# A change to a kernel

A Trainium2 kernel in Tile. Each change is traced through the code before it is run; then its result is given, and at the end why.

## The inputs

From the reference program:

~~~python
D_MODEL = 2048
BATCH = 1
SEQ = 256
DEPTH = 1
N_HEADS = 16
HEAD_DIM = D_MODEL // N_HEADS
N_KV_GROUPS = 4
CMP_BLOCK = 32
CMP_STRIDE = 16
SLC_BLOCK = 64
N_SELECT = 16
WINDOW = 512
Q_BLOCK = 64
PHI_HIDDEN = HEAD_DIM
FORCE_BONUS = 1.0e4
ROPE_THETA = 10000.0
CONV_DIM = D_MODEL
CONV_WIDTH = 3
D_INNER = D_MODEL
SSD_HEAD_DIM = 64
SSD_HEADS = D_INNER // SSD_HEAD_DIM
SSD_GROUPS = 4
SSD_STATE = 128
SSD_CONV = 4
SSD_CHUNK = 128
D_FF = 4 * D_MODEL
PLE_DIM = 256
N_BRANCHES = 3
EPS = 1e-6
KV_DIM = N_KV_GROUPS * HEAD_DIM
SSD_XBC = D_INNER + 2 * SSD_GROUPS * SSD_STATE
PROJ_WIDTHS = (N_HEADS * HEAD_DIM, KV_DIM, KV_DIM, KV_DIM, KV_DIM, KV_DIM, KV_DIM, N_HEADS * 3,
               CONV_DIM, CONV_DIM, CONV_DIM, D_INNER, SSD_XBC, SSD_HEADS, N_BRANCHES * D_MODEL)
PROJ_TOTAL = sum(PROJ_WIDTHS)
kernel_name = 'hybrid_nsa_shortconv_ssd_block'
~~~

The reference program's inputs, by name, type and shape:

~~~text
x: float32 [1, 256, 2048]
p: float32 [1, 1, 256, 256]
positions: int32 [1, 256]
g_mix: float32 [1, 2048]
w_in: float32 [1, 2048, 22608]
nsa_pe_k: float32 [1, 32, 128]
nsa_pe_v: float32 [1, 32, 128]
phi_k_w1: float32 [1, 4096, 128]
phi_k_b1: float32 [1, 128]
phi_k_w2: float32 [1, 128, 128]
phi_k_b2: float32 [1, 128]
phi_v_w1: float32 [1, 4096, 128]
phi_v_b1: float32 [1, 128]
phi_v_w2: float32 [1, 128, 128]
phi_v_b2: float32 [1, 128]
sconv_w: float32 [1, 3, 2048]
ssd_conv_w: float32 [1, 4, 3072]
ssd_conv_b: float32 [1, 3072]
ssd_dt_bias: float32 [1, 32]
ssd_a_log: float32 [1, 32]
ssd_d: float32 [1, 32]
ssd_norm_g: float32 [1, 2048]
w_o: float32 [1, 2048, 2048]
g_mlp: float32 [1, 2048]
w_up: float32 [1, 2048, 8192]
w_down: float32 [1, 8192, 2048]
g_ple: float32 [1, 2048]
w_ple: float32 [1, 256, 2048]
w_ple_gate: float32 [1, 2048, 2048]
g_final: float32 [2048]
~~~

## The kernel

This version passes the check below. Parts that the changes do not touch are left out, as marked.

~~~python
import numpy as np
import concourse.bacc as _bacc
import concourse.bass as bass
import concourse.tile as _tile
from concourse import mybir
from concourse.bass_utils import run_bass_kernel_spmd
F32 = mybir.dt.float32
R32 = mybir.dt.float32r
I32 = mybir.dt.int32
AF = mybir.ActivationFunctionType
OP = mybir.AluOpType
AX = mybir.AxisListType
D = 2048
T = 256
FF = 8192
EPS = 1e-6
NEG = -1.0e30
SCALE = 128 ** -0.5
C_Q, C_KC, C_VC, C_KS, C_VS, C_KW, C_VW = 0, 2048, 2560, 3072, 3584, 4096, 4608
C_GN, C_CB, C_CC, C_CU, C_Z, C_X = 5120, 5168, 7216, 9264, 11312, 13360
C_B, C_C, C_DT, C_GM = 15408, 15920, 16432, 16464
INV_FREQ = [
# ... lines 23 to 31 left out
TURN = [0.1591796875, -2.4750828742980957e-05, 6.421032594516873e-09,
        -3.943512183468556e-13, 7.35089072945172e-17]
NB4, NT, WIDTH, BUDGET, WARM, XB, LAG, NRAW, LAG2, NW = 10, 12, 4, 1200.0, 14, 1, 2, 6, 2, 4
def _units():
    u = [("kc", 0, C_KC), ("ks", 0, C_KS), ("vs", 0, C_VS), ("kw", 0, C_KW), ("vw", 0, C_VW),
         ("vc", 0, C_VC), ("small", 0, 0), ("B", 0, C_B), ("C", 0, C_C)]
    for j in range(4):
        o = 512 * j
        u += [("g0", j, C_GM + o), ("q", j, C_Q + o), ("x", j, C_X + o), ("z", j, C_Z + o),
              ("g2", j, C_GM + 4096 + o), ("cc", j, C_CC + o), ("cu", j, C_CU + o),
              ("cb", j, C_CB + o), ("g1", j, C_GM + 2048 + o)]
    return u
def _pieces(name):
    if name in ("vc", "g0"):
        return [256] * 8
    return [128] * 2 if name == "small" else [256, 256, 128] * 4 if name in ("B", "C") else [512] * 8
class Stream:
    def __init__(self, nc, tc, pool, specs, depth):
        self.nc, self.tc, self.pool, self.specs, self.depth = nc, tc, pool, specs, depth
        self.raw, self.parts, self.nl, self.nv = {}, {}, 0, 0
    def load(self, upto):
        while self.nl <= min(upto, len(self.specs) - 1):
            r = self.pool.tile([128, 1024], F32, tag="raw", name="raw", bufs=self.depth)
            self.nc.sync.dma_start(r, self.specs[self.nl][0])
            self.raw[self.nl] = r
            self.nl += 1
    def convert(self, upto):
        nc = self.nc
        while self.nv <= min(upto, len(self.specs) - 1):
            n = self.specs[self.nv][1]
            self.load(self.nv + self.depth - 1)
            s = self.raw.pop(self.nv)
            w = self.pool.tile([128, 2, 1024], R32, tag="w", name="w", bufs=NW)
            with self.tc.high_priority(offset=2000):
                nc.scalar.activation(w[:, 0], s, AF.Copy)
                nc.vector.tensor_tensor(w[:, 1], s, w[:, 0].bitcast(F32), OP.subtract)
            self.parts[self.nv] = w.rearrange("p a (k n) -> p a k n", n=n)
            self.nv += 1
    def get(self, i):
        self.convert(i + 1)
        return self.parts.pop(i)
class Side:
    def __init__(self, width):
        self.jobs, self.credit, self.width, self.done = [], 0.0, width, set()
    def push(self, g, name=None, needs=()):
        self.jobs.append((g, name, needs))
    def _step(self, job):
        g, name, needs = job
        if not self.done.issuperset(needs):
            return None
        try:
            return next(g)
        except StopIteration:
            self.jobs.remove(job)
            self.done.add(name)
            return 0
    def run(self, ns):
        self.credit = min(self.credit + ns, 2 * ns)
        for job in self.jobs[:self.width]:
            if self.credit <= 0:
                break
            self.credit -= self._step(job) or 0
    def finish(self, *names):
        while any(not names or n in names for _, n, _ in self.jobs):
            for job in self.jobs[:self.width]:
                self._step(job)
def _kern(tc, xT, xn, pT, pos, wbig, consts, colp, rowp, w2p, normg, gfin, cw, scwr, out):
    nc = tc.nc
    V, S, PE, G = nc.vector, nc.scalar, nc.tensor, nc.gpsimd
    from contextlib import ExitStack
    es = ExitStack()
    pool = lambda name, **k: es.enter_context(tc.tile_pool(name=name, **k))
    cst = pool("cst", bufs=1)
    sb = pool("sb", bufs=1)
    psum = pool("psum", bufs=4, space=bass.MemoryType.PSUM)
    dram = pool("dram", bufs=1, space=bass.MemoryType.DRAM)
    def b4(shape, dt=F32, name="b4"):
        return sb.tile(shape, dt, tag="b4", name=name, bufs=NB4)
    def tt(shape, dt=F32, name="t"):
        return sb.tile(shape, dt, tag="t", name=name, bufs=NT)
    def kv(shape, dt=F32, name="kv"):
        return sb.tile(shape, dt, tag="kv", name=name, bufs=9)
    def sm(shape, dt=F32, name="sm"):
        return sb.tile(shape, dt, tag="sm", name=name, bufs=16)
    def acc(shape=(128, 512)):
        return psum.tile(list(shape), F32, tag="acc", name="acc", bufs=4)
    def halves(tag):
        return [psum.tile([128, 2, T], F32, tag=tag, name="half", bufs=4) for _ in range(4)]
    def ps(shape=(128, 512)):
        return psum.tile(list(shape), F32, tag="s", name="s", bufs=4)
    def split(h, lo, src, scale=None):
        if scale is None:
            S.activation(h, src, AF.Copy)
            V.tensor_tensor(lo, src, h.bitcast(F32), OP.subtract)
        else:
            S.activation(h, src, AF.Copy, scale=scale)
            V.scalar_tensor_tensor(lo, src, scale, h.bitcast(F32), op0=OP.mult, op1=OP.subtract)
    def mm3(o, a, b, start, stop):
        (ah, al), (bh, bl) = a, b
        PE.matmul(o, ah, bh, start=start, stop=False)
        PE.matmul(o, ah, bl, start=False, stop=False)
        PE.matmul(o, al, bh, start=False, stop=stop)
    def bc(ap, shape):
        return ap.to_broadcast(list(shape))
    def rowbc(t, off, n):
        return bass.AP(tensor=t.tensor, offset=t.offset + off, ap=[[0, 128], [1, n]])
    def sl(i, n=128):
        return slice(n * i, n * i + n)
    units = _units()
    npiece = wbig.shape[0]
    widths = [w for name, _, _ in units for w in _pieces(name)]
    widths += [512] * (npiece - len(widths))
    ws = Stream(nc, tc, sb, [(wbig[i], widths[i]) for i in range(npiece)], NRAW)
    side = Side(WIDTH)
    cur = [0]
    def both():
        cur[0] += 1
        return ws.get(cur[0] - 1)
    def piece():
        w = both()
        return w[:, 0], w[:, 1]
    zero = tt([128, 512], name="zero")
    V.memset(zero, 0.0)
    zr = tt([128, 512], R32, name="zr")
    S.activation(zr, zero, AF.Copy)
    wu = ps()
    for i in range(WARM):
        PE.matmul(wu, zr[:, 0:128], zr, start=True, stop=True)
    kb = cst.tile([128, 512], F32, name="kb")
    col = cst.tile([128, 155], F32, name="col")
    row = cst.tile([128, 224], F32, name="row")
    posi = cst.tile([128, 2], I32, name="posi")
    xw = tt([128, 2, 128], name="w2raw")
    nc.sync.dma_start(col, colp)
    xr, xb = [], []
    for c in range(4):
        r = b4([128, 4, T], name="xr")
        for h in range(2 if c == 0 else 1):
            q = slice(2 * h, 2 * h + 2) if c == 0 else slice(0, 4)
            nc.sync.dma_start(r[:, q], xT[:, 4 * c + q.start:4 * c + q.stop, :])
            if c == 0:
                ws.load(h)
        xr.append(r)
        if c == 1:
            ws.load(3)
        if c == 2:
            ws.load(4)
        if c == 1:
            nc.sync.dma_start(posi, pos)
            nc.sync.dma_start(kb, consts)
        if c == 2:
            nc.sync.dma_start(row, rowbc(rowp, 0, 224))
            nc.sync.dma_start(xw, w2p)
    def load_xb(c):
        n = len(xb)
        if n < 4 and (n or c >= XB):
            xb.append(kv([128, 2, 512], name="xb"))
            nc.sync.dma_start(xb[n], xn[:, :, sl(n, 512)])
    ident, cbias, tri = kb[:, 0:128], kb[:, 128:256], kb[:, 256:384]
    cmpb = kb[:, 384:416].rearrange("p (m n) -> p m n", m=2)
    cmpm = kb[:, 416:448].rearrange("p (m n) -> p m n", m=2)
    inv = kb[:, 448:512]
    g_mix, g_mlp, g_ple = col[:, 0:16], col[:, 16:32], col[:, 32:48]
    pe_k, pe_v = col[:, 48:80], col[:, 80:112]
    b1k, b1v, b2k = col[:, 112:113], col[:, 113:114], col[:, 114:115]
    cwb = col[:, 115:155].rearrange("p (s a) -> p s a", a=5)
    dtb, alog, dsk, b2v = row[:, 0:32], row[:, 32:64], row[:, 64:96], row[:, 96:224]
    def aT(name):
        return sb.tile([128, 4, 2, T], R32, tag="aT", name=name, bufs=4)
    def part(a, i, kk, q):
        return a[i][:, kk, q] if isinstance(a, tuple) else a[:, kk, i, q]
    hT = []
    for c in range(4):
        a = aT("hT")
        h, lo = a[:, :, 0], a[:, :, 1]
        for k in range(4):
            split(h[:, k], lo[:, k], xr[c][:, k], scale=g_mix[:, 4 * c + k:4 * c + k + 1])
            if c == 0 and k % 2:
                ws.convert(k // 2)
        hT.append(a)
    def rsqrt(dst, ss, n, count):
        v = sm([128, n], name="v")
        V.tensor_scalar(v, ss, 1.0 / count, EPS, op0=OP.mult, op1=OP.add)
        i = sm([128, n], I32, name="i")
        V.tensor_scalar(i, v.bitcast(I32), 1, None, op0=OP.logical_shift_right)
        y = sm([128, n], name="y")
        V.tensor_scalar(y.bitcast(I32), i, -1.0, float(0x5F3759DF), op0=OP.mult, op1=OP.add)
        a = sm([128, n], name="a")
        for k in range(3):
            V.scalar_tensor_tensor(a, y, -0.5, y, op0=OP.mult, op1=OP.mult)
            V.tensor_tensor(a, a, v, OP.mult)
            V.scalar_tensor_tensor(dst if k == 2 else y, a, 1.5, y, op0=OP.add, op1=OP.mult)
    def sumsq(parts, src, m, i):
        scr = tt([128, 512], name="scr")
        S.activation(scr, src, AF.Square, accum_out=parts[:, m, i:i + 1])
    rs = cst.tile([128, 2], F32, name="rs")
    ssp = cst.tile([128, 2, 4], F32, name="ssp")
    trir = cst.tile([128, 128], R32, name="trir")
    cosT = cst.tile([128, 2, 64], F32, name="cosT")
    sinT = cst.tile([128, 2, 2, 64], F32, name="sinT")
    posf = cst.tile([128, 2], F32, name="posf")
    expa = cst.tile([128, 32], F32, name="expa")
    def rstd_job():
        for n in range(4):
            while len(xb) <= n:
                yield None
            for m in range(2):
                sumsq(ssp, xb[n][:, m], m, n)
            yield 600
        ss = cst.tile([128, 2], F32, name="ss")
        V.tensor_reduce(ss, ssp, axis=AX.X, op=OP.add)
        rsqrt(rs, ss, 2, D)
        yield 1000
    def lag(n=0):
        for _ in range(LAG + n):
            yield None
    def rope_tables():
        V.tensor_copy(posf, posi)
        ang = tt([128, 128], name="ang")
        for m in range(2):
            V.tensor_scalar(ang[:, sl(m, 64)], inv, posf[:, m:m + 1], None, op0=OP.mult)
        ah = tt([128, 128], R32, name="ah")
        al = tt([128, 128], name="al")
        S.activation(ah, ang, AF.Copy)
        V.tensor_tensor(al, ang, ah.bitcast(F32), OP.subtract)
        yield 600
        terms = [(1, 3), (0, 4), (1, 2), (0, 3), (1, 1), (0, 2), (1, 0), (0, 1), (0, 0)]
        s = tt([128, 128], name="s")
        def frac(dst, src):
            i = tt([128, 128], I32, name="i")
            f = tt([128, 128], name="f")
            V.tensor_copy(i, src)
            V.tensor_copy(f, i)
            V.tensor_tensor(dst, src, f, OP.subtract)
        for n, (a, d) in enumerate(terms):
            p = tt([128, 128], name="p")
# ... lines 268 to 282 left out
        V.tensor_scalar(c, c, -1.0, 0.25, op0=OP.mult, op1=OP.add)
        tp = 2.0 * float(np.pi)
        S.activation(sinT[:, :, 1], s2, AF.Sin, scale=tp)
        S.activation(sinT[:, :, 0], s2, AF.Sin, scale=-tp)
        S.activation(cosT, c.rearrange("p (m i) -> p m i", m=2), AF.Sin, scale=tp)
        S.activation(expa, alog, AF.Exp)
        S.activation(trir, tri, AF.Copy)
        yield 1500
    scr, scu = {}, {}
    for j in range(4):
        scr[j] = dram.tile([259, 512], F32, name="scrx%d" % j)
        G.dma_start(scr[j][0:3, :], zero[0:3, :])
        scu[j] = dram.tile([258, 512], F32, name="scru%d" % j)
        G.dma_start(scu[j][0:2, :], zero[0:2, :])
    acsd = dram.tile([32, 2, 128], F32, name="acsd")
    kT = [kv([128, 2, 528], R32, name="kT") for _ in range(4)]
    vv = {(b, m): kv([128, 2, 512], R32, name="vv") for b in range(2) for m in range(2)}
    K_AT = {(0, 1): 0, (0, 0): 128, (1, 0): 272, (1, 1): 400}
    vcg = cst.tile([128, 4, 128], R32, name="vcg")
    pc = cst.tile([128, 2, 4, 3, 32], F32, name="pc")
    cbm = cst.tile([128, 2, 4, 128], F32, name="cbm")
    ct1 = cst.tile([128, 2, 512], R32, name="ct1")
    b0 = cst.tile([128, 2, 512], R32, name="b0")
    gt = cst.tile([128, 2, 48], F32, name="gt")
    dtt = cst.tile([128, 2, 32], F32, name="dtt")
    acs = cst.tile([128, 2, 32], F32, name="acs")
    ea = cst.tile([128, 2, 32], F32, name="ea")
    G.memset(pc, 0.0)
    w2h = cst.tile([128, 2, 128], R32, name="w2h")
    w2l = cst.tile([128, 2, 128], R32, name="w2l")
    hN = []
    def norm_job():
        ones = tt([128, 128], R32, name="ones")
        S.activation(ones, ident, AF.Copy, scale=0.0, bias=1.0)
        dg = tt([128, 2, 128], name="dg")
        for m in range(2):
            V.tensor_scalar(dg[:, m], ident, rs[:, m:m + 1], None, op0=OP.mult)
        dh, dl = tt([128, 256], R32, name="dh"), tt([128, 256], R32, name="dl")
        split(dh, dl, dg.rearrange("p m t -> p (m t)"))
        yield 900
        yield from lag()
        p = ps([128, 256])
        PE.matmul(p, ones, dh, start=True, stop=False)
        PE.matmul(p, ones, dl, start=False, stop=True)
        rb = tt([128, 256], name="rb")
        S.activation(rb, p, AF.Copy)
        yield 300
        for c in range(4):
# ... lines 331 to 334 left out
    def renorm():
        for c in range(4):
            a = aT("hN")
            split(a[:, :, 0], a[:, :, 1], xr[c])
            hN.append(a)
    def rope(dst, src, m):
        t = tt([128, 4, 2, 64], name="rt")
        V.tensor_tensor(dst, src, bc(cosT[:, m, None, None, :], [128, 4, 2, 64]), OP.mult)
        for h in range(2):
            V.tensor_tensor(t[:, :, h], src[:, :, 1 - h], bc(sinT[:, m, h, None, :], [128, 4, 64]), OP.mult)
        V.tensor_tensor(dst, dst, t, OP.add)
    def rview(ap):
        return ap.rearrange("p (h a i) -> p h a i", h=4, a=2)
    def transpose4(src):
        p = ps()
        for g in range(4):
            PE.transpose(p[:, sl(g)], src[:, sl(g)], ident)
        return p
    cT = {}
    def k_job(ev, br):
        if br == 2:
            cT[0] = b4([128, 4, T], name="cT")
        rr = []
        for m in range(2):
# ... lines 359 to 363 left out
        for m in range(2):
# ... lines 365 to 367 left out
            else:
                o = K_AT[br, m]
                for g in range(4):
                    split(kT[g][:, 0, o:o + 128], kT[g][:, 1, o:o + 128], p[:, sl(g)])
            yield 900
    def conv_x(j, dst):
        steps = [(hf, m) for hf in range(2) for m in range(2)]
        taps, src = {}, {}
        def load(n):
            hf, m = steps[n]
            if m == 0:
                w, bias = b4([128, 4, 256], name="cw"), tt([128, 256], name="cbias")
                off = (2 * j + hf) * 1280
                G.dma_start(w, rowbc(cw, off, 1024).rearrange("p (a c) -> p a c", a=4))
                G.dma_start(bias, rowbc(cw, off + 1024, 256))
                taps[hf] = w, bias
            src[n] = b4([128, 4, 256], name="cv")
            s = scr[j]
            nc.sync.dma_start(src[n], bass.AP(tensor=s.tensor, offset=s.offset + 128 * m * 512 + 256 * hf,
                                              ap=[[512, 128], [512, 4], [1, 256]]))
# ... lines 388 to 403 left out
    def conv_t(dst, accs, w):
        for s in range(4):
            u, d = accs[:, s], dst[:, s]
            V.tensor_scalar(d, u, w[:, s, 3:4], w[:, s, 4:5], op0=OP.mult, op1=OP.add)
            for i in range(1, 4):
                V.scalar_tensor_tensor(d[:, i:], u[:, :T - i], w[:, s, 3 - i:4 - i], d[:, i:],
                                       op0=OP.mult, op1=OP.add)
# ... lines 411 to 437 left out
    def dt_job(ev):
# ... lines 439 to 447 left out
        n = [128, 64]
        a, e, z, z2, s = (sm(n, name=q) for q in ("a", "e", "z", "z2", "s"))
        V.scalar_tensor_tensor(a, x, -1.0, x, op0=OP.mult, op1=OP.max)
        S.activation(e, a, AF.Exp, scale=-1.0)
        V.tensor_scalar(z, e, 2.0, None, op0=OP.add)
        V.reciprocal(z, z)
# ... lines 454 to 458 left out
        V.scalar_tensor_tensor(s, s, 1.0, z, op0=OP.add, op1=OP.mult)
        V.tensor_scalar(a, x, 0.0, None, op0=OP.max)
        V.scalar_tensor_tensor(f(dtt), s, 2.0, a, op0=OP.mult, op1=OP.add)
        da = sm([128, 2, 32], name="da")
        V.scalar_tensor_tensor(da, dtt, -1.0, bc(expa[:, None, :], [128, 2, 32]), op0=OP.mult, op1=OP.mult)
        dh, dl = sm([128, 64], R32, name="dh"), sm([128, 64], R32, name="dl")
        split(dh, dl, f(da))
        yield 3000
        yield from lag(LAG2)
        p = ps()
        PE.matmul(p[:, 0:64], trir, dh, start=True, stop=False)
        PE.matmul(p[:, 0:64], trir, dl, start=False, stop=True)
        V.tensor_copy(f(acs), p[:, 0:64])
        S.activation(ea, acs, AF.Exp)
        yield 300
        yield from lag(LAG2)
        p = ps()
        o = tt([128, 2, 128], name="acsT")
        for m in range(2):
            PE.transpose(p[0:32, sl(m)], acs[:, m], ident)
        V.tensor_copy(o[0:32], p[0:32, 0:256].rearrange("p (m l) -> p m l", m=2))
        G.dma_start(acsd, o[0:32])
        yield 300
    blk = {}
    def blk_job(which):
        pe = (pe_k, pe_v)[which]
        v = cT[which].rearrange("p g (n s) -> p g n s", s=16)
        for c in range(4):
            a, sh = (v[:, :, 0:15], 8 * c) if c < 2 else (v[:, :, 1:16], 8 * c - 16)
            b = tt([128, 8, 60], name="blk")
            for g in range(4):
                V.tensor_tensor(b[:, :, sl(g, 15)].rearrange("p j n -> p n j"), a[:, g, :, sh:sh + 8],
                                bc(pe[:, None, sl(c, 8)], [128, 15, 8]), OP.add)
            s = b4([128, 8, 2, 64], R32, name="blks")
            G.memset(s.bitcast(F32), 0.0)
            split(s[:, :, 0, 0:60], s[:, :, 1, 0:60], b)
            blk[which, c] = s
            yield 1500
    hp = {}
    def phi_piece(which, c):
        w = both()
        if c == 0:
            hp[which] = ps([128, 2, 128])
        s = blk.pop((which, c))
        for k in range(8):
            st = s[:, k].rearrange("p a n -> p (a n)")
            PE.matmul(hp[which], st, w[:, :, k], start=c == 0 and k == 0, stop=c == 3 and k == 7)
    def phi_job(which):
        q = tt([128, 2, 128], name="hq")
        S.activation(q, hp.pop(which), AF.Copy)
        yield 300
        yield from lag(LAG2)
        p = ps([128, 2, 2, 64])
        for i in range(2):
            PE.transpose(p[:, i].rearrange("p a n -> p (a n)"), q[:, i], ident)
        s = tt([128, 64], name="hs")
        V.tensor_reduce(s, p.rearrange("p a b n -> p n (a b)"), axis=AX.X, op=OP.add)
        h = tt([128, 4, 15], name="hid")
        S.activation(h, s[:, 0:60].rearrange("p (g n) -> p g n", g=4), AF.Silu, bias=(b1k, b1v)[which])
        if which == 0:
            hh, hl = tt([128, 60], R32, name="hh"), tt([128, 60], R32, name="hl")
            split(hh, hl, h.rearrange("p g n -> p (g n)"))
            yield 600
            yield from lag(LAG2)
            p = ps([128, 60])
            mm3(p, (w2h[:, 0], w2l[:, 0]), (hh, hl), True, True)
            k = tt([128, 4, 15], name="kcmp")
            S.activation(k, p.rearrange("p (g n) -> p g n", g=4), AF.Identity, bias=b2k)
            for g in range(4):
                split(kT[g][:, 0, 256:271], kT[g][:, 1, 256:271], k[:, g])
            yield 700
        else:
            hv = b4([128, 2, 4, 4, 32], R32, name="hv")
            G.memset(hv.bitcast(F32), 0.0)
            for r in range(4):
                split(hv[:, 0, :, r, 0:15], hv[:, 1, :, r, 0:15], h)
            yield 1000
            yield from lag(LAG2)
            p = ps()
            for g in range(4):
                st = [hv[:, i, g].rearrange("p r n -> p (r n)") for i in range(2)]
                mm3(p[:, sl(g)], st, (w2h[:, 1], w2l[:, 1]), True, True)
            vc = tt([128, 4, 128], name="vc")
            V.tensor_tensor(vc, p.rearrange("p (g d) -> p g d", g=4), bc(b2v[:, None, :], [128, 4, 128]), OP.add)
            S.activation(vcg, vc, AF.Copy)
            V.tensor_tensor(vcg[64:96], vc[64:96], vcg[64:96].bitcast(F32), OP.subtract)
            yield 1300
    sig0, sig1, sig2, zs, cbe, mg, have = {}, {}, {}, {}, {}, {}, {}
    def merge(j, dst, a, b):
        m = tuple(sorted(dst))
        o = mg[j][:, :, 128 * m[0]:128 * m[-1] + 128]
        new = [x for x in m if x not in have[j]]
        assert len(new) in (0, len(m))
        have[j].update(m)
        if new and b is None:
            V.tensor_copy(o, a)
        elif new:
            V.tensor_tensor(o, a, b, OP.mult)
        elif b is None:
            V.tensor_tensor(o, o, a, OP.add)
        else:
            for s in range(2):
                t = tt([128, 2, 128 * len(m)], name="mt")
                V.tensor_tensor(t, a[:, 2 * s:2 * s + 2], b[:, 2 * s:2 * s + 2], OP.mult)
                V.tensor_tensor(o[:, 2 * s:2 * s + 2], o[:, 2 * s:2 * s + 2], t, OP.add)
    def merged(j):
        if j not in mg:
            mg[j] = kv([128, 4, T], name="mg")
            have[j] = set()
    def attn_job(j, ev):
# ... lines 569 to 574 left out
        yield from lag()
        for m in range(2):
            p = transpose4(rr[m])
            qh, ql = tt([128, 4, 128], R32, name="qh"), tt([128, 4, 128], R32, name="ql")
            split(qh, ql, p.rearrange("p (h t) -> p h t", h=4))
            qq.append((qh, ql))
            yield 600
        yield from lag()
        k0, k1 = kT[j][:, 0], kT[j][:, 1]
        gates = [gt[:, m, 12 * j:12 * j + 12].rearrange("p (h b) -> p h b", b=3) for m in range(2)]
        cs, pt, ot, npv = {}, {}, {}, {}
        def pv(m, v, p):
            if m not in ot:
                ot[m] = ps()
                npv[m] = 0
            n = npv[m]
            npv[m] += 1
            first, last = n == 0, n == (2 if m == 0 else 4)
            if isinstance(v, tuple):
                mm3(ot[m], v, p, first, last)
            else:
                PE.matmul(ot[m], v, p, start=first, stop=last)
        def scores(m, kind, hs):
            qh, ql = qq[m]
            lo, n = {"b": (128, 272), "s": (0, 272), "w": (272, 256)}[kind]
            p = ps()
            for i, h in enumerate(hs):
                mm3(p[:, n * i:n * i + n], (qh[:, h], ql[:, h]), (k0[:, lo:lo + n], k1[:, lo:lo + n]), True, True)
            return p
        def softmax(m, kind, hs, p, e):
            nr, nk = e.shape[1], e.shape[2]
            mx, su, cf = sm([128, 2], name="mx"), sm([128, 2], name="su"), sm([128, 2], name="cf")
            g = gates[m][:, hs[0]:hs[0] + len(hs), :]
            if kind == "b":
                v = p[:, 0:288].rearrange("p (a k) -> p a k", k=144)[:, :, 0:128]
                d, gg = v, g[:, 0, 1:3]
            elif kind == "s":
                v = p[:, None, 0:256]
                d, gg = v[:, :, 0:128], g[:, 0, 1:2]
            else:
                v = p.rearrange("p (a k) -> p a k", k=256)
                d, gg = v[:, :, 128:256], g[:, :, 2]
            V.tensor_tensor(d, d, bc(cbias[:, None, :], [128, nr, 128]), OP.add)
            if kind != "w":
                c = 128 if kind == "b" else 256
                V.tensor_tensor(cs[m][:, hs[0]], p[:, c:c + 16], cmpb[:, m], OP.add)
            V.tensor_reduce(mx[:, :nr], v, axis=AX.X, op=OP.max)
            V.tensor_scalar(mx[:, :nr], mx[:, :nr], -SCALE, None, op0=OP.mult)
            for r in range(nr):
                S.activation(e[:, r], v[:, r], AF.Exp, bias=mx[:, r:r + 1], scale=SCALE, accum_out=su[:, r:r + 1])
            V.reciprocal(cf[:, :nr], su[:, :nr])
            V.tensor_tensor(cf[:, :nr], cf[:, :nr], gg, OP.mult)
            V.tensor_tensor(e, e, bc(cf[:, :nr, None], [128, nr, nk]), OP.mult)
        def spread(m, kind, u, p):
            if (m, kind) not in pt:
                pt[m, kind] = (b4([128, 2, 4, 128], R32, name="pth"), b4([128, 2, 4, 128], R32, name="ptl"))
            h, lo = (x[:, :, 2 * u:2 * u + 2].rearrange("p a h t -> p h a t") for x in pt[m, kind])
            split(h, lo, p.rearrange("p (h a t) -> p h a t", h=2, a=2))
        def values(m, kind):
            ph, pl = (x.rearrange("p a h t -> p a (h t)") for x in pt.pop((m, kind)))
            for a in range(2):
                b, st = {"b": (a, 0), "s": (0, 1 - a), "w": (1, a)}[kind]
                v = vv[b, st]
                pv(m, (v[:, 0, sl(j)], v[:, 1, sl(j)]), (ph[:, a], pl[:, a]))
        def compressed(m):
            s = cs.pop(m)
            mx, su, cf = sm([128, 4], name="mx"), sm([128, 4], name="su"), sm([128, 4], name="cf")
            V.tensor_reduce(mx, s, axis=AX.X, op=OP.max)
            V.tensor_tensor(s, s, bc(mx[:, :, None], [128, 4, 16]), OP.subtract)
            S.activation(s, s, AF.Exp, scale=SCALE)
            V.tensor_tensor(s, s, bc(cmpm[:, m, None, :], [128, 4, 16]), OP.mult)
            V.tensor_reduce(su, s, axis=AX.X, op=OP.add)
            V.tensor_scalar(su, su, 0.5, None, op0=OP.max)
            V.reciprocal(cf, su)
            V.tensor_tensor(cf, cf, gates[m][:, :, 0], OP.mult)
            V.tensor_tensor(s, s, bc(cf[:, :, None], [128, 4, 16]), OP.mult)
            V.tensor_copy(pc[:, m, :, :, 0:16], bc(s[:, :, None, :], [128, 4, 3, 16]))
        seq = [(0, "b", [h]) for h in range(4)] + [(1, "s", [h]) for h in range(4)]
        seq += [(1, "w", [0, 1]), (1, "w", [2, 3])]
        due, et, step = [], {}, 0
        def at(k, f):
            due.append((step + k, f))
        def turn(m, kind, u, e):
            spread(m, kind, u, transpose4(e))
            if u == 1:
                at(1 + LAG, lambda: values(m, kind))
        def turn_compressed(m):
            x = ps()
            for h in range(4):
                PE.transpose(x[0:96, sl(h)], pc[:, m, h].rearrange("p a n -> p (a n)"), ident)
            w = tt([128, 512], R32, name="pct")
            S.activation(w[0:96], x[0:96], AF.Copy)
            V.tensor_tensor(w[32:64], x[32:64], w[32:64].bitcast(F32), OP.subtract)
            at(1 + LAG, lambda: pv(m, vcg[0:96, j], w[0:96]))
        while step < len(seq) or due:
            now = [f for k, f in due if k <= step]
            due = [(k, f) for k, f in due if k > step]
            cost = 600 * len(now)
            for f in now:
                f()
            for m in list(ot):
                if npv[m] == (3 if m == 0 else 5):
                    merged(j)
                    merge(j, [m], ot.pop(m).rearrange("p (h t) -> p h t", h=4), sig0[j][:, :, sl(m)])
                    cost += 600
            if step < len(seq):
                m, kind, hs = seq[step]
                u = hs[0] // 2
                if m not in cs and kind != "w":
                    cs[m] = sm([128, 4, 16], name="cs")
                if (m, kind, u) not in et:
                    et[m, kind, u] = tt([128, 2, 256] if kind == "w" else [128, 2, 2, 128] if kind == "b"
                                        else [128, 2, 1, 256], name="e")
# ... lines 688 to 690 left out
                if hs[-1] % 2:
                    f = "p a k -> p (a k)" if kind == "w" else "p a b k -> p (a b k)"
                    at(1 + LAG, lambda m=m, kind=kind, u=u, e=e.rearrange(f): turn(m, kind, u, e))
                    if kind != "w" and u == 1:
                        compressed(m)
                        cost += 1000
                        at(1 + LAG, lambda m=m: turn_compressed(m))
            step += 1
            yield cost
    def ssd_job(j):
        xs = b4([128, 2, 512], name="xs")
        yield from conv_x(j, xs)
        ng = tt([128, 512], name="ng")
        G.dma_start(ng, rowbc(normg, 512 * j, 512))
        hd = slice(8 * j, 8 * j + 8)
        v8 = lambda a: a.rearrange("p (h d) -> p h d", h=8)
        g = sl(j)
        sth = stl = None
        for m in range(2):
# ... lines 710 to 715 left out
            xdt = tt([128, 512], name="xdt")
            V.tensor_tensor(v8(xdt), v8(xs[:, m]), bc(dtt[:, m, hd, None], [128, 8, 64]), OP.mult)
            xhl = []
            for hf in range(2):
                x = tt([128, 4, 2, 64], R32, name="xhl")
                split(x[:, :, 0], x[:, :, 1], xdt[:, sl(hf, 256)].rearrange("p (h d) -> p h d", h=4))
                xhl.append(x)
            dte = sm([128, 8], name="dte") if m == 0 else None
            y = tt([128, 512], name="y")
            V.tensor_tensor(v8(y), v8(xs[:, m]), bc(dsk[:, hd, None], [128, 8, 64]), OP.mult)
            yield 1900
            yds = []
            for hf in range(2):
                e = es_[hf]
                h0 = 8 * j + 4 * hf
                for h in range(4):
                    V.tensor_scalar(e[:, h], e[:, h], acs[:, m, h0 + h:h0 + h + 1], 0.0,
                                    op0=OP.subtract, op1=OP.min)
                S.activation(e, e, AF.Exp)
                if m == 0:
                    V.tensor_copy(dte[:, sl(hf, 4)], e[:, :, 127])
                V.tensor_tensor(e, e, bc(cbm[:, m, j, None, :], [128, 4, 128]), OP.mult)
                mh, ml = tt([128, 4, 128], R32, name="mh"), tt([128, 4, 128], R32, name="ml")
                split(mh, ml, e)
                yield 1800
                yield from lag()
                yd = ps([128, 4, 2, 64])
                for h in range(4):
                    PE.matmul(yd[:, h].rearrange("p a d -> p (a d)"), mh[:, h],
                              xhl[hf][:, h].rearrange("p a d -> p (a d)"), start=True, stop=False)
                    PE.matmul(yd[:, h, 0], ml[:, h], xhl[hf][:, h, 0], start=False, stop=True)
                yv = y[:, sl(hf, 256)].rearrange("p (h d) -> p h d", h=4)
                for a in range(2):
                    V.tensor_tensor(yv, yv, yd[:, :, a], OP.add)
                yield 700
            if m == 0:
                V.tensor_tensor(v8(xdt), v8(xdt), bc(dte[:, :, None], [128, 8, 64]), OP.mult)
                dh, dl = tt([128, 512], R32, name="dh"), tt([128, 512], R32, name="dl")
                split(dh, dl, xdt)
# ... lines 755 to 782 left out
    def sconv_job(j, u):
# ... lines 784 to 812 left out
        for m in range(2):
# ... lines 814 to 820 left out
            yield 600
    def unit(kind, lhs, accs, before=None, after=None, apart=False):
        for c in range(4):
            if before is not None:
# ... lines 825 to 854 left out
    def half_units(name, dst, after=None):
# ... lines 856 to 874 left out
    def join(dst, u, a):
        S.activation(u, a[:, 1], AF.Copy)
        V.tensor_tensor(dst, a[:, 0], u, OP.add)
    def evac(accs, func, scale=False):
        ev = b4([128, 2, 512], name="ev")
        with tc.high_priority(offset=1000):
            for m in range(2):
                if scale:
                    S.activation(ev[:, m], accs[m], func, scale=rs[:, m:m + 1])
                else:
                    S.activation(ev[:, m], accs[m], func)
        return ev
# ... lines 887 to 915 left out
            def after(c):
                side.finish("blk%d" % w_)
                phi_piece(w_, c)
                if c == 3:
                    side.push(phi_job(w_), "phi%d" % w_)
                    if w_ == 0:
                        side.push(blk_job(1), "blk1")
# ... lines 923 to 988 left out
    def before_wo(c):
        if c == 3:
            side.finish()
        mTs[c] = aT("mT")
        split(mTs[c][:, :, 0], mTs[c][:, :, 1], mg[c])
    def norm_T(n, gains, dst, parts):
        a = aT("h2")
        h, lo = a[:, :, 0], a[:, :, 1]
        for m in range(2):
            sumsq(parts, x1[n][:, m], m, n)
            p = transpose4(x1[n][:, m])
            for k in range(4):
                split(h[:, k, sl(m)], lo[:, k, sl(m)], p[:, sl(k)], scale=gains[:, 4 * n + k:4 * n + k + 1])
            yield 1500
        dst[n] = a
    def rstd(parts, name):
        s = cst.tile([128, 2], F32, name=name + "s")
        r = cst.tile([128, 2], F32, name=name)
        V.tensor_reduce(s, parts, axis=AX.X, op=OP.add)
        rsqrt(r, s, 2, D)
        return r
    h2, ss2 = {}, cst.tile([128, 2, 4], F32, name="ss2")
# ... lines 1011 to 1018 left out
    h3, ss3 = {}, cst.tile([128, 2, 4], F32, name="ss3")
# ... lines 1020 to 1025 left out
    for q in range(4):
        act = {}
        def act_job(a, n, accs):
            h, lo = b4([128, 4, T], R32, name="acth"), b4([128, 4, T], R32, name="actl")
            for i in range(2):
                t, u = tt([128, 2, T], name="a"), tt([128, 2, T], name="al")
                with tc.high_priority(offset=1000):
                    for s in range(2):
                        join(t[:, s], u[:, s], accs[2 * i + s])
                V.scalar_tensor_tensor(t, t, 0.0, t, op0=OP.max, op1=OP.mult)
                split(h[:, sl(i, 2)], lo[:, sl(i, 2)], t)
            a[n] = (h, lo)
        for n in range(4):
            accs = halves(("acc", "s")[n % 2])
            unit("P", _Drain(h2, side) if q == n == 0 else h2, accs)
            if q == n == 0:
                rs2 = rstd(ss2, "rs2")
                r2 = cst.tile([128, 2], F32, name="r2")
# ... lines 1044 to 1055 left out
    def ple(n):
        for a in range(2):
            pp[n + a] = kv([128, 2, 512], name="pp")
            wh, wl = piece()
            for m in range(2):
                p = acc()
                for k in range(2):
                    mm3(p, (pTh[:, k, sl(m)], pTl[:, k, sl(m)]), (wh[:, k], wl[:, k]), k == 0, k == 1)
                S.activation(pp[n + a][:, m], p, AF.Copy)
    ple(0)
    rs3 = None
    ss4 = cst.tile([128, 2, 5], F32, name="ss4")
    dummy = cst.tile([128, 2], F32, name="dummy")
# ... lines 1069 to 1086 left out
    for n in range(4):
# ... lines 1088 to 1093 left out
        for m in range(2):
# ... lines 1095 to 1100 left out
            if m == 0:
# ... lines 1102 to 1106 left out
                continue
            r1 = sm([128, 1], name="r1")
            with tc.high_priority(offset=2000):
                gated(n, m, accs[m], [sl(i, 256) for i in range(2)])
                V.tensor_reduce(s4, ss4[:, m, 0:5], axis=AX.X, op=OP.add)
                v, y, a = sm([128, 1], name="v"), sm([128, 1], name="y"), sm([128, 1], name="a")
                V.tensor_scalar(v, s4, 1.0 / D, EPS, op0=OP.mult, op1=OP.add)
                S.activation(y, v, AF.Sqrt)
# ... lines 1115 to 1120 left out
            for eng, i, q in ((S, 1, 0), (S, 0, 1), (V, 1, 1), (S, 2, 1), (V, 2, 0), (V, 3, 0)):
                rq = (r1, r)[q]
                if eng is S:
                    S.activation(pp[i][:, q], pp[i][:, q], AF.Copy, scale=rq)
                else:
                    V.tensor_scalar(pp[i][:, q], pp[i][:, q], rq, None, op0=OP.mult)
# ... lines 1127 to 1129 left out
class _Drain:
    def __init__(self, parts, side):
        self.parts, self.side = parts, side
    def __getitem__(self, c):
        if c not in self.parts:
            self.side.finish()
        return self.parts[c]
def _pack(w, c0, n=512):
    r = 1024 // n
    k = w.shape[0] // (128 * r)
    return w[:, c0:c0 + n].reshape(k, r, 128, n).transpose(0, 2, 1, 3).reshape(k, 128, 1024)
def _layout(inp):
    a = {k: np.asarray(v) for k, v in inp.items()}
    win, wo, up, dn = a["w_in"][0], a["w_o"][0], a["w_up"][0], a["w_down"][0]
    wple, wg = a["w_ple"][0], a["w_ple_gate"][0]
    ch = []
    for name, j, c in _units():
        if name == "small":
            ch.append(np.concatenate([win[:, C_GN:C_GN + 48], win[:, C_DT:C_DT + 32],
                                      np.zeros((D, 48), np.float32)], axis=1)
                      .reshape(2, 8, 128, 128).transpose(0, 2, 1, 3).reshape(2, 128, 1024))
        elif name in ("B", "C"):
            w1 = a["phi_k_w1" if name == "B" else "phi_v_w1"][0]
            w1 = w1.reshape(2, 16, 128, 128).transpose(0, 2, 1, 3).reshape(2, 128, 2048)
            w1 = w1.reshape(2, 128, 2, 1024).transpose(0, 2, 1, 3).reshape(4, 128, 1024)
            q = np.concatenate([_pack(win, c + 256 * i, 256) for i in range(2)])
            for i in range(4):
                ch += [q[2 * i:2 * i + 2], w1[i:i + 1]]
        elif name in ("vc", "g0"):
            ch += [_pack(win, c + 256 * i, 256) for i in range(2)]
        else:
# ... lines 1161 to 1168 left out
    for n in range(4):
        if n % 2 == 0:
            ch += [_pack(wple, 512 * i) for i in (n, n + 1)]
        ch.append(_pack(wg, 512 * n))
    wbig = np.concatenate(ch, axis=0)
    x = a["x"][0]
    xT = np.ascontiguousarray(x.T.reshape(16, 128, T).transpose(1, 0, 2))
    xn = np.ascontiguousarray(x.reshape(2, 128, D).transpose(1, 0, 2))
    pT = np.ascontiguousarray(a["p"][0, 0].T.reshape(2, 128, T).transpose(1, 0, 2))
    pos = np.ascontiguousarray(a["positions"][0].reshape(2, 128).T)
    t = np.arange(128)
    ident = np.eye(128, dtype=np.float32)
    cb = np.where(t[None, :] <= t[:, None], np.float32(0), np.float32(NEG)).astype(np.float32)
    tri = (t[:, None] <= t[None, :]).astype(np.float32)
    n = np.arange(16)
    ok = (16 * n[None, None, :] + 31 <= t[:, None, None] + 128 * np.arange(2)[None, :, None]) & (n < 15)
    cmpb = np.where(ok, np.float32(0), np.float32(NEG)).astype(np.float32).reshape(128, 32)
    cmpm = ok.astype(np.float32).reshape(128, 32)
    inv = np.broadcast_to(np.array(INV_FREQ, dtype=np.uint32).view(np.float32)[None, :], (128, 64))
    consts = np.ascontiguousarray(np.concatenate([ident, cb, tri, cmpb, cmpm, inv], axis=1))
    cT = lambda v: v.reshape(16, 128).T
    c1 = lambda v: v.reshape(128, 1)
    cwa = np.concatenate([a["ssd_conv_w"][0], a["ssd_conv_b"]], axis=0)
    cb5 = cwa[:, 2048:].reshape(5, 8, 128)
    colp = np.ascontiguousarray(np.concatenate(
        [cT(a["g_mix"][0]), cT(a["g_mlp"][0]), cT(a["g_ple"][0]), a["nsa_pe_k"][0].T, a["nsa_pe_v"][0].T,
         c1(a["phi_k_b1"][0]), c1(a["phi_v_b1"][0]), c1(a["phi_k_b2"][0]),
         cb5.transpose(2, 1, 0).reshape(128, 40)], axis=1))
    scwr = np.ascontiguousarray(a["sconv_w"][0].reshape(3, 4, 512).transpose(1, 0, 2)).reshape(-1)
    rowp = np.concatenate([a["ssd_dt_bias"][0], a["ssd_a_log"][0], a["ssd_d"][0], a["phi_v_b2"][0]])
    w2p = np.ascontiguousarray(np.stack([a["phi_k_w2"][0], a["phi_v_w2"][0]], axis=1))
    cwa = np.ascontiguousarray(cwa[:, :2048].reshape(5, 8, 256).transpose(1, 0, 2)).reshape(-1)
    return {"xT": xT, "xn": xn, "pT": pT, "pos": pos, "wbig": wbig, "consts": consts,
            "colp": colp, "rowp": rowp, "w2p": w2p, "normg": np.ascontiguousarray(a["ssd_norm_g"][0]),
            "gfin": a["g_final"], "cw": cwa, "scwr": scwr}
def kernel(**inputs):
    arrays = _layout(inputs)
    nc = _bacc.Bacc("TRN2", target_bir_lowering=False, num_devices=1,
                    dynamic_dma_scratch_size=4096)
    aps = [nc.dram_tensor(k, list(v.shape), mybir.dt.from_np(v.dtype), kind="ExternalInput").ap()
           for k, v in arrays.items()]
    o = nc.dram_tensor("out", [128, 2, D], F32, kind="ExternalOutput").ap()
    with _tile.TileContext(nc) as tc:
        _kern(tc, *aps, o)
    if not nc.is_finalized():
        nc.finalize()
    r = run_bass_kernel_spmd(nc, [arrays], core_ids=[0])
    y = r.results[0]["out"]
    return np.ascontiguousarray(y.transpose(1, 0, 2).reshape(1, T, D))
~~~

## The check

Each version is built for the chip and then run in the instruction-level simulator with its race detector on. The run must end, and the outputs must be finite and agree with the reference within bounds. A version can fail by a data race, a semaphore race, a deadlock, NaN or inf, wrong values, a read of memory that it has not written, or a refusal by the build. The simulator fills memory that was never written with NaN and refuses most reads of bytes that still belong to an earlier tile. Tile gives a tile its slot at its first write; tiles of one tag take their slots in the order in which the code first writes them, while other ready work may be reordered; a deadlock over slots is found when the kernel is built.

## Change 1, to the kernel above

~~~diff
--- before.py
+++ after.py
@@ -157,7 +157,7 @@
     wu = ps()
     for i in range(WARM):
         PE.matmul(wu, zr[:, 0:128], zr, start=True, stop=True)
-    kb = cst.tile([128, 512], F32, name="kb")
+    kb = cst.tile([128, 513], F32, name="kb")
     col = cst.tile([128, 155], F32, name="col")
     row = cst.tile([128, 224], F32, name="row")
     posi = cst.tile([128, 2], I32, name="posi")
@@ -190,7 +190,7 @@
     ident, cbias, tri = kb[:, 0:128], kb[:, 128:256], kb[:, 256:384]
     cmpb = kb[:, 384:416].rearrange("p (m n) -> p m n", m=2)
     cmpm = kb[:, 416:448].rearrange("p (m n) -> p m n", m=2)
-    inv = kb[:, 448:512]
+    inv, vlow = kb[:, 448:512], kb[:, 512:513]
     g_mix, g_mlp, g_ple = col[:, 0:16], col[:, 16:32], col[:, 32:48]
     pe_k, pe_v = col[:, 48:80], col[:, 80:112]
     b1k, b1v, b2k = col[:, 112:113], col[:, 113:114], col[:, 114:115]
@@ -299,7 +299,7 @@
     vv = {(b, m): kv([128, 2, 512], R32, name="vv") for b in range(2) for m in range(2)}
     K_AT = {(0, 1): 0, (0, 0): 128, (1, 0): 272, (1, 1): 400}
     vcg = cst.tile([128, 4, 128], R32, name="vcg")
-    pc = cst.tile([128, 2, 4, 3, 32], F32, name="pc")
+    pc = cst.tile([128, 2, 4, 4, 16], F32, name="pc")
     cbm = cst.tile([128, 2, 4, 128], F32, name="cbm")
     ct1 = cst.tile([128, 2, 512], R32, name="ct1")
     b0 = cst.tile([128, 2, 512], R32, name="b0")
@@ -528,10 +528,9 @@
                 split(kT[g][:, 0, 256:271], kT[g][:, 1, 256:271], k[:, g])
             yield 700
         else:
-            hv = b4([128, 2, 4, 4, 32], R32, name="hv")
+            hv = b4([128, 2, 4, 8, 16], R32, name="hv")
             G.memset(hv.bitcast(F32), 0.0)
-            for r in range(4):
-                split(hv[:, 0, :, r, 0:15], hv[:, 1, :, r, 0:15], h)
+            split(hv[:, 0, :, :, 0:15], hv[:, 1, :, :, 0:15], bc(h[:, :, None, :], [128, 4, 8, 15]))
             yield 1000
             yield from lag(LAG2)
             p = ps()
@@ -541,7 +540,7 @@
             vc = tt([128, 4, 128], name="vc")
             V.tensor_tensor(vc, p.rearrange("p (g d) -> p g d", g=4), bc(b2v[:, None, :], [128, 4, 128]), OP.add)
             S.activation(vcg, vc, AF.Copy)
-            V.tensor_tensor(vcg[64:96], vc[64:96], vcg[64:96].bitcast(F32), OP.subtract)
+            V.scalar_tensor_tensor(vcg, vcg.bitcast(F32), vlow, vc, op0=OP.mult, op1=OP.add)
             yield 1300
     sig0, sig1, sig2, zs, cbe, mg, have = {}, {}, {}, {}, {}, {}, {}
     def merge(j, dst, a, b):
@@ -590,10 +589,13 @@
             n = npv[m]
             npv[m] += 1
             first, last = n == 0, n == (2 if m == 0 else 4)
-            if isinstance(v, tuple):
+            if v is not None:
                 mm3(ot[m], v, p, first, last)
-            else:
-                PE.matmul(ot[m], v, p, start=first, stop=last)
+                return
+            o = ot[m].rearrange("p (u s t) -> p s u t", s=2, t=128)
+            for s in range(2):
+                r = slice(64 * s, 64 * s + 64)
+                PE.matmul(o[:, s], vcg[r, j], p[r], start=first, stop=last)
         def scores(m, kind, hs):
             qh, ql = qq[m]
             lo, n = {"b": (128, 272), "s": (0, 272), "w": (272, 256)}[kind]
@@ -648,7 +650,7 @@
             V.reciprocal(cf, su)
             V.tensor_tensor(cf, cf, gates[m][:, :, 0], OP.mult)
             V.tensor_tensor(s, s, bc(cf[:, :, None], [128, 4, 16]), OP.mult)
-            V.tensor_copy(pc[:, m, :, :, 0:16], bc(s[:, :, None, :], [128, 4, 3, 16]))
+            V.tensor_copy(pc[:, m, :, 0:3, :], bc(s[:, :, None, :], [128, 4, 3, 16]))
         seq = [(0, "b", [h]) for h in range(4)] + [(1, "s", [h]) for h in range(4)]
         seq += [(1, "w", [0, 1]), (1, "w", [2, 3])]
         due, et, step = [], {}, 0
@@ -659,13 +661,14 @@
             if u == 1:
                 at(1 + LAG, lambda: values(m, kind))
         def turn_compressed(m):
-            x = ps()
-            for h in range(4):
-                PE.transpose(x[0:96, sl(h)], pc[:, m, h].rearrange("p a n -> p (a n)"), ident)
-            w = tt([128, 512], R32, name="pct")
-            S.activation(w[0:96], x[0:96], AF.Copy)
-            V.tensor_tensor(w[32:64], x[32:64], w[32:64].bitcast(F32), OP.subtract)
-            at(1 + LAG, lambda: pv(m, vcg[0:96, j], w[0:96]))
+            x = ps([128, 2, 128])
+            for u in range(2):
+                PE.transpose(x[:, u], pc[:, m, 2 * u:2 * u + 2].rearrange("p h a n -> p (h a n)"), ident)
+            w = tt([128, 2, 128], R32, name="pct")
+            S.activation(w, x, AF.Copy)
+            for r in (slice(32, 64), slice(96, 128)):
+                V.tensor_tensor(w[r], x[r], w[r].bitcast(F32), OP.subtract)
+            at(1 + LAG, lambda: pv(m, None, w))
         while step < len(seq) or due:
             now = [f for k, f in due if k <= step]
             due = [(k, f) for k, f in due if k > step]
@@ -1185,7 +1188,8 @@
     cmpb = np.where(ok, np.float32(0), np.float32(NEG)).astype(np.float32).reshape(128, 32)
     cmpm = ok.astype(np.float32).reshape(128, 32)
     inv = np.broadcast_to(np.array(INV_FREQ, dtype=np.uint32).view(np.float32)[None, :], (128, 64))
-    consts = np.ascontiguousarray(np.concatenate([ident, cb, tri, cmpb, cmpm, inv], axis=1))
+    vlow = np.where(t // 16 % 4 == 1, np.float32(-1), np.float32(0)).astype(np.float32)[:, None]
+    consts = np.ascontiguousarray(np.concatenate([ident, cb, tri, cmpb, cmpm, inv, vlow], axis=1))
     cT = lambda v: v.reshape(16, 128).T
     c1 = lambda v: v.reshape(128, 1)
     cwa = np.concatenate([a["ssd_conv_w"][0], a["ssd_conv_b"]], axis=0)
~~~

### Trace

**Step 1. Hunks in order.**
- `kb` widens to [128, 513] (pool `cst`).
- `vlow = kb[:, 512:513]`, a new pointer scalar.
- `pc` becomes [128, 2, 4, 4, 16], 512 floats instead of 768.
- `hv` becomes [128, 2, 4, 8, 16] (tag `b4`), one broadcast `split`.
- `vcg` low part: `scalar_tensor_tensor` in place over 128 partitions.
- `pv`: compressed branch becomes two 64-row matmuls into strided views of `ot[m]` (PSUM tag `s`).
- `compressed` writes `pc[:, m, :, 0:3, :]`.
- `turn_compressed`: two full transposes into `x` [128, 2, 128], `w` [128, 2, 128], subtract on two quadrants.
- `_layout`: `vlow` column appended to `consts`.

**Step 2. `kb`, `vlow`.** `consts` has 128·3 + 32 + 32 + 64 + 1 = 513 columns, and `nc.sync.dma_start(kb, consts)` writes all of them. `vlow` is -1 where `t // 16 % 4 == 1`: partitions 16-31 and 80-95. `kb` grows by a few bytes and `pc` shrinks by 1 KiB, so space falls.

**Step 3. `hv`.** 2·4·8·16·4 = 4096 bytes, as before. `G.memset` covers column 15. Output and input of `split` are [128, 4, 8, 15], three free dimensions; all operands start at partition 0. `st` is `(r n)` = 128 columns, so partition 16r+n of `vc` holds block n, and n = 15 holds the bias alone. All rows are written.

**Step 4. `vcg`.** `S.activation(vcg, vc, AF.Copy)` writes the rounded high part. Then `vcg = hi·vlow + vc`, written as R32: on partitions 16-31 and 80-95 it is vc − hi, the low part; elsewhere it is vc rounded, the high part again. Within each 64-row half: rows 0-15 hi, 16-31 lo, 32-47 hi, 48-63 hi. Operands and pointer scalar all start at partition 0 in SBUF.

**Step 5. `pc`, `x`, `w`.** `G.memset(pc, 0.0)` zeroes a = 3, which is never rewritten. `(h a n)` is 2·4·16 = 128 contiguous columns. After the transpose, row 64s + 16a + n of `x[:, u]` holds the probability of head 2u+s, for a = 0..2, and zero for a = 3. Both transposes fill disjoint halves of one bank, nothing accumulates, and all of `x` is written. The subtract acts on rows 32-63 and 96-127: a = 2 becomes the low part, a = 3 stays 0. Each half pairs p_hi·v_hi, p_hi·v_lo, p_lo·v_hi, 0·v_hi, the three terms of `mm3`. The two inputs are one PSUM and one SBUF operand with equal start partition.

**Step 6. Output view.** `"p (u s t) -> p s u t"` with s = 2, t = 128: `o[:, s]` addresses columns 256u + 128s + t, head 2u+s, which matches the `(h t)` layout read by `merge`. The moving operand `p[r]` is [64, 2, 128], 256 columns. `vcg[r, j]` is [64, 128] and starts on the same partition as `p[r]`, 0 or 64, a legal row position.

**Step 7. Which `pv` call is the compressed one?** LAG = 2, so `at(1 + LAG)` is three steps later.
- m = 0: step 1 queues turn(u=0) at 4. Step 3 queues turn(u=1) at 6 and `turn_compressed(0)` at 6. At step 6 turn queues `values(0,"b")` at 9, then `turn_compressed` queues `pv` at 9. At step 9 `values` makes n = 0, 1; compressed is n = 2: first False, last True.
- m = 1: step 7 queues turn(1,s,1) and `turn_compressed(1)` at 10; step 8 and 9 queue the "w" turns at 11 and 12. Step 13: `values(1,"s")` n = 0, 1, compressed n = 2. Step 15: `values(1,"w")` n = 3, 4. Compressed has first False, last False.

Lines 688 to 690 are left out.

**Step 8. Does a second start clear the first half?** `start=first` is False in both matmuls for both m. The n = 0 `mm3` wrote all 512 columns on 128 partitions, so every written-bit is set and both matmuls add. For m = 0 both carry `stop=True`; the Trainium skill, "PSUM — Partial Sum Buffer", states that the last flag acts as no flag. By that page the s = 1 matmul therefore continues on columns that are disjoint from s = 0, and on the chip the flags leave the sums right. Whether the builder objects to a second stop is something the Trainium skill does not say.

**Step 9. Do the two matmuls collide in the bank?** `ot[m] = ps()` is [128, 512] fp32, 2048 bytes per partition, exactly one bank. The loop issues:
- s = 0: rows 0-63 of the array, tile position (0, 0), writes columns 0-127 and 256-383 on partitions 0-127.
- s = 1: rows 64-127, tile position (64, 0), writes columns 128-255 and 384-511 on partitions 0-127.

These are different row tiles, same bank, all four quadrants in common, issued back to back. The Trainium skill, "TensorE: Matmul & The Clock Gate", states that matmuls start and end in program order but that those on distinct row groups run concurrently, starting about 4 ns apart. Program order thus does not keep the writes apart. The PSUM page states that two TensorE writes from different row tiles of one tiling mode into one bank and quadrant raise the collision error at four or more columns per matmul, and that software must separate them; here each writes 256 columns. Does a printed line separate them? Both read the same `w` and `vcg`, ready before the first starts, so no data wait falls between them. Tile gives two TensorE instructions queue order only, and no separate PSUM tile appears. The old code used one matmul over rows 0-95 and had no such pair. The conflict is present on every schedule, first at j = 0, m = 0, step 9.

**Step 10. Slots.** `x`, `w`, `hv` keep their tags and allocation points; the four transposes become two, and no wait disappears. No new slot cycle arises.

**Step 11. Weighing.** Layout, initialisation and arithmetic close in steps 2 to 8. Build risks exist (broadcast R32 split, strided matmul output, double stop), but no stated rule refuses them. The certain fault is step 9: `PE.matmul(o[:, s], vcg[r, j], p[r], ...)` for s = 0 and s = 1 writes one bank from two row tiles with nothing between them. The version is expected to fail with a PSUM bank conflict in the first compressed `pv`.

Verdict before the run: it fails with a data race (chance of passing: 14 in 100).

### Result

The version failed with a data race.

~~~text
PsumBankConflict: PSUM bank conflict (core 0): PE WRITE(s_3098) and the earlier PE WRITE(s_3098) both use PSUM bank 3, partitions 0-31, and nothing orders them: the earlier instruction is PE instruction #1592 and engine PE is only synchronized with PE instructions through #1563. PSUM collision: two Tensor Engine matmuls from different row tiles (stationary operands at SBUF partitions 0 and 64, tiling mode 64x128) write the same PSUM bank quadrant (partitions 0-127 and 0-127) without ordering. The PE array runs different row tiles of one tiling mode concurrently; on trn2 this is NRT error 1004 (PSUM_COLLISION) at 4 or more fp32 columns per matmul and silently wrong sums at 1-2 columns.
Prior Instruction I-3105 :  PE Matmult out=[dt.float32@s_3098_set:[[512, 128], [256, 2], [1, 128]]] in=[dt.float32r@pct_2932_set:[[256, 64], [1, 256]], dt.float32r@vcg_192_set:[[512, 64], [1, 128]]] start_tensor_calc=False stop_tensor_calc=True tile_size=(64, 128) tile_position=(0, 0) 
Current Instruction I-3106 :  PE Matmult out=[dt.float32@s_3098_set+128:[[512, 128], [256, 2], [1, 128]]] in=[dt.float32r@pct_2932_set+16384:[[256, 64], [1, 256]], dt.float32r@vcg_192_set+32768:[[512, 64], [1, 128]]] start_tensor_calc=False stop_tensor_calc=True tile_size=(64, 128) tile_position=(64, 0)  update:S[PE_49]+=8
~~~

## Trying a fix

Step 9 found this: I-3105 and I-3106 are the s = 0 and s = 1 matmuls into `ot[m]` (s_3098, bank 3), at tile positions (0, 0) and (64, 0). A block-diagonal `w` lets one 128-row matmul replace both, without another PSUM slot.

~~~diff
--- before.py
+++ after.py
@@ -590,11 +590,8 @@
             npv[m] += 1
             first, last = n == 0, n == (2 if m == 0 else 4)
-            if v is not None:
+            if isinstance(v, tuple):
                 mm3(ot[m], v, p, first, last)
-                return
-            o = ot[m].rearrange("p (u s t) -> p s u t", s=2, t=128)
-            for s in range(2):
-                r = slice(64 * s, 64 * s + 64)
-                PE.matmul(o[:, s], vcg[r, j], p[r], start=first, stop=last)
+            else:
+                PE.matmul(ot[m], v, p, start=first, stop=last)
         def scores(m, kind, hs):
             qh, ql = qq[m]
@@ -665,9 +662,11 @@
             for u in range(2):
                 PE.transpose(x[:, u], pc[:, m, 2 * u:2 * u + 2].rearrange("p h a n -> p (h a n)"), ident)
-            w = tt([128, 2, 128], R32, name="pct")
-            S.activation(w, x, AF.Copy)
-            for r in (slice(32, 64), slice(96, 128)):
-                V.tensor_tensor(w[r], x[r], w[r].bitcast(F32), OP.subtract)
-            at(1 + LAG, lambda: pv(m, None, w))
+            w = tt([128, 2, 2, 128], R32, name="pct")
+            V.memset(w.bitcast(F32), 0.0)
+            for s in range(2):
+                q, r = slice(64 * s, 64 * s + 64), slice(64 * s + 32, 64 * s + 64)
+                S.activation(w[q, :, s], x[q], AF.Copy)
+                V.tensor_tensor(w[r, :, s], x[r], w[r, :, s].bitcast(F32), OP.subtract)
+            at(1 + LAG, lambda: pv(m, vcg[:, j], w.rearrange("p u s t -> p (u s t)")))
         while step < len(seq) or due:
             now = [f for k, f in due if k <= step]
~~~

One matmul now spans all 128 rows, so no second row tile exists. Columns (u s t) are heads 2u+s, and the zeros cancel the other half's rows. `w` takes 2048 bytes in tag `t`, as the kernel before the change had. The two transposes and the packed layout stay. Remaining risks are the memset through a bitcast, used already for `hv`, a shifted schedule, and values that the first fault hid; all look small. Chance of passing: 88 in 100.

The patched version passed the check.

The run confirms that the patched version builds, ends without the conflict and agrees with the reference; it was not run on a chip. The patch cures the fault: one matmul leaves no second row tile. It gives up the two 64-row matmuls and any overlap between them, and adds a `V.memset` and a second copy. Packed transposes stay. A second `ps()` tile, summed afterwards, would be another place to mend, not tried.

## Why change 1 failed

The rule comes from the message and from the PSUM page that step 9 cites: different row tiles of one tiling mode run concurrently and must not write one bank and quadrant unordered, even on disjoint columns. Before the change, the single matmul over `vcg[0:96, j]` formed no such pair. By that page a chip would be harmed too: at 256 columns it raises error 1004 (not run on a chip).

The trace in hindsight. Step 9 decided it, and it holds. One detail of step 5 is false: `x` is [128, 2, 128] fp32, 1 KiB per partition, so the two transposes fill halves of `x`, a quarter of the bank each, not halves of the bank; the verdict does not rest on it. The result settles the build doubts of steps 8 and 11: the broadcast split, the strided output and the second stop were all built. The message's `start_tensor_calc=False stop_tensor_calc=True` on both matmuls matches the m = 0 count of step 7, which rested partly on left-out lines of `attn_job`. The message does not name j, but its `vcg_192_set` operand stands at offset 0 for s = 0 and at 32768 = 64·512 for s = 1, so j = 0. The failing version's own sums were not run to a comparison. The patched version keeps the layouts of steps 3 to 5 up to `x`, and the folding of `vcg` in step 4, and its outputs agreed with the reference; the strided output view of step 6 and the two accumulating matmuls of step 8 are gone from it.

To carry over. When matmuls of one tiling mode take operands that start at different row positions (partitions 0 and 64 here), check whether their outputs share a PSUM bank and quadrant and whether a wait orders them; disjoint columns and program order do not separate row tiles.
